# A change to a kernel

A Trainium2 kernel in Tile. Each change is traced through the code before it is run; then its result is given, and at the end why.

## The inputs

From the reference program:

~~~python
D_MODEL = 1024
BATCH = 1
SEQ = 512
DEPTH = 2
N_MIXERS = 2
BLOCK_Q = 128
EPS = 1e-6
FOX_HEADS = 16
FOX_HEAD_DIM = D_MODEL // FOX_HEADS
FOX_IN = 3 * D_MODEL + FOX_HEADS
FORGET_BIAS_INIT = 3.0
MLA_HEADS = 16
MLA_Q_RANK = 384
MLA_KV_RANK = 256
MLA_NOPE_DIM = 64
MLA_ROPE_DIM = 32
MLA_V_DIM = 64
MLA_QK_DIM = MLA_NOPE_DIM + MLA_ROPE_DIM
MLA_IN = MLA_Q_RANK + MLA_KV_RANK + MLA_ROPE_DIM
ROPE_THETA = 10000.0
N_GROUPS = 4
EXPERTS_PER_GROUP = 4
N_EXPERTS = N_GROUPS * EXPERTS_PER_GROUP
TOP_K_IN_GROUP = 2
D_EXPERT = 256
N_FOX_LAYERS = (DEPTH + 1) // 2
N_MLA_LAYERS = DEPTH // 2
kernel_name = "fox_mla_hier_moe_adaln_trunk"
~~~

The reference program's inputs, by name, type and shape:

~~~text
x: float32 [1, 512, 1024]
c: float32 [1, 1024]
positions: int32 [1, 512]
w_ada: float32 [2, 1024, 6144]
b_ada: float32 [2, 6144]
mix_norm: float32 [2, 1024]
ffn_norm: float32 [2, 1024]
fox_w_in: float32 [1, 1024, 3088]
fox_b_f: float32 [1, 16]
fox_q_norm: float32 [1, 64]
fox_k_norm: float32 [1, 64]
fox_w_out: float32 [1, 1024, 1024]
mla_w_in: float32 [1, 1024, 672]
mla_q_lat_norm: float32 [1, 384]
mla_kv_lat_norm: float32 [1, 256]
mla_w_uq: float32 [1, 384, 1536]
mla_w_ukv: float32 [1, 256, 2048]
mla_q_norm: float32 [1, 96]
mla_k_norm: float32 [1, 96]
mla_w_out: float32 [1, 1024, 1024]
moe_w_grp: float32 [2, 1024, 4]
moe_b_grp: float32 [2, 4]
moe_w_rt: float32 [2, 1024, 16]
moe_b_rt: float32 [2, 16]
moe_w_gate: float32 [2, 16, 1024, 256]
moe_w_up: float32 [2, 16, 1024, 256]
moe_w_down: float32 [2, 16, 256, 1024]
~~~

## The kernel

This version passes the check below. Parts that the changes do not touch are left out, as marked.

~~~python
import math
from contextlib import ExitStack
import numpy as np
import concourse.bass as bass
import concourse.tile as tile
from concourse import mybir
F32 = mybir.dt.float32
F32R = mybir.dt.float32r
BF16 = mybir.dt.bfloat16
I32 = mybir.dt.int32
AF = mybir.ActivationFunctionType
OP = mybir.AluOpType
# ... lines 13 to 15 left out
P = 128
D = 1024
S = 512
NT = S // P
KC = D // P
# ... lines 21 to 24 left out
N_EXP = 16
D_EXP = 256
CAP = 100
N_OVF = 10
FOX_LAG = 2
MLA_LAG = 4
QR, KVR, RD = 384, 256, 32
QKD = 96
THETA = 10000.0
XE, PLACE = 3, 4
MRAW2, MRAW3 = (2, 1), 2
NRAW, NSP = 8, 4
W0, W1, WE = ("fadg", "fadg"), ("ddgg", "ddgg"), "dddg"
GB = 16
NFIRST = 2
HPOOL = (1, 3)
# ... lines 41 to 46 stand in the diff
    def __init__(self, ctx, tc, io):
        self.ctx, self.tc, self.nc, self.io = ctx, tc, tc.nc, io
    def setup(self):
        ctx, tc, nc = self.ctx, self.tc, self.nc
        pool = lambda name, bufs=1, **k: ctx.enter_context(tc.tile_pool(name=name, bufs=bufs, **k))
        self.const = pool("const")
        self.small = pool("small", 2)
        self.wraw = pool("wraw", NRAW)
        self.wsp = pool("wsp", NSP)
        self.psum = pool("psum", 1, space=PSUM)
        self.dram = pool("dram", 1, space=DRAM)
        c = self.const
        jp = self.wraw.tile([P, P], I32, name="jp", tag="wraw")
        nc.gpsimd.iota(jp, pattern=[[1, P]], base=0, channel_multiplier=-1)
        self.ident = c.tile([P, P], F32, name="ident")
        nc.vector.tensor_scalar(self.ident, jp, 0.0, None, op0=OP.is_equal)
# ... lines 63 to 71 left out
        nc.vector.tensor_scalar(self.ranks[1], self.ranks[3], -2.0, 1.0, op0=OP.mult, op1=OP.add)
        nc.vector.memset(self.ranks[2], -1.0)
        self.prow = c.tile([P, 1], F32, name="prow")
        nc.gpsimd.iota(self.prow, pattern=[[0, 1]], base=0, channel_multiplier=1,
                       allow_small_or_imprecise_dtypes=True)
        self.first32 = c.tile([P, 1], F32, name="first32")
        nc.vector.tensor_reduce(self.first32, self.ident[:, 0:P:32], axis=AX.X, op=OP.add)
        self.eps = c.tile([P, 1], F32, name="eps")
        nc.vector.memset(self.eps, EPS)
    def ps(self, tag, shape=(P, 512)):
        bufs = {"mm": 2, "s": 2, "pt": 2, "pv": 1, "ad": 1}[tag]
        return self.psum.tile([P, 512], F32, name="ps_" + tag, tag=tag, bufs=bufs)
    def mm3(self, out, lhs, rhs, start, stop):
        mm = self.nc.tensor.matmul
        (lh, ll), (rh, rl) = lhs, rhs
        mm(out, lh, rh, start=start, stop=False)
        mm(out, lh, rl, start=False, stop=False)
        mm(out, ll, rh, start=False, stop=stop)
    def split(self, shape, src, name, eng=None, pool=None):
        hi, lo = (pool.tile(shape, F32R, name=name + a) if pool else
                  self.wsp.tile(shape, F32R, name=name + a, tag="w" + a) for a in "hl")
        self.nc.scalar.copy(hi, src)
        (eng or self.nc.vector).tensor_sub(lo, src, hi.bitcast(F32))
        return hi, lo
    def rsqrt(self, ssq, n, inv_n, name, add=None):
        nc, sm = self.nc, self.small
        y = sm.tile([P, n], F32, name="rsy" + name)
        nc.scalar.activation(y, ssq, AF.Ln, bias=self.eps if add is None else add, scale=inv_n)
        nc.scalar.activation(y, y, AF.Exp, scale=-0.5)
        v = sm.tile([P, n], F32, name="rsv" + name)
        nc.vector.tensor_scalar(v, ssq, inv_n, EPS if add is None else add, op0=OP.mult, op1=OP.add)
# ... lines 103 to 105 left out
        nc.vector.scalar_tensor_tensor(y, t, 1.5, y, op0=OP.add, op1=OP.mult)
# ... lines 107 to 111 left out
    def cond(self):
# ... lines 113 to 115 left out
        cs = c.tile([P, KC], F32, name="csil")
        nc.scalar.activation(cs, cc, AF.Silu)
        self.crep = c.tile([P, KC, 32], F32, name="crep")
        nc.vector.tensor_copy(self.crep, cs.unsqueeze(2).to_broadcast([P, KC, 32]))
    def ada_load(self, i, pair, k):
        out = []
        for u in range(2):
            w = self.wraw.tile([P, D], F32, name="wraw", tag="wraw")
            self.nc.sync.dma_start(w, _ap(self.io["w_ada"], i * D * 6 * D + k * P * 6 * D + (2 * pair + u) * D,
                                          [[6 * D, P], [1, D]]))
            out.append(w)
        return out
    def advance(self, work):
        while work:
            if next(work[0], self) is not self:
                return
            work.pop(0)
    def ada(self, i, pair, rows):
        nc, sm = self.nc, self.small
        bias, norm = (self.wraw.tile([P, 512], F32, name=f"ab{u}", tag="wraw") for u in range(2))
        nc.sync.dma_start(bias, _ap(self.io["b_ada"], i * 6 * D + pair * 2 * D, [[512, 4], [0, 32], [1, 512]]))
        if pair != 1:
            g0 = 64 if pair == 0 else 0
            src = self.io["mix_norm" if pair == 0 else "ffn_norm"]
            nc.sync.dma_start(norm[g0:g0 + 64], _ap(src, i * D, [[512, 2], [0, 32], [1, 512]]))
        p = self.ps("ad")
        nxt = self.ada_load(i, pair, 0)
        for k in range(KC):
            ws, nxt = nxt, self.ada_load(i, pair, k + 1) if k + 1 < KC else None
            for g in range(4):
                nc.tensor.matmul(p[32 * g:32 * g + 32, :], self.crep[:, k, :],
                                 ws[g // 2][:, (g % 2) * 512:(g % 2) * 512 + 512],
# ... lines 148 to 152 left out
        if pair != 1:
            r = out[g0:g0 + 64]
            nc.vector.scalar_tensor_tensor(r, r, 1.0, norm[g0:g0 + 64], op0=OP.add, op1=OP.mult)
        rows[i, pair] = self.dram.tile([4, 512], F32, name=f"arows{i}{pair}")
        nc.sync.dma_start(rows[i, pair], out[0:P:32, :])
    def ada_first(self, pool):
        nc = self.nc
        bias, norm = (pool.tile([P, 2, 256], F32, name=f"ab{u}") for u in range(2))
        for half in range(2):
            part = lambda name, u: _ap(self.io[name], u * D + half * 512, [[256, 2], [0, 32], [1, 256]])
# ... lines 163 to 166 left out
            for k in range(KC):
                w = self.wraw.tile([P, 2, 512], F32, name="wraw", tag="wraw")
                nc.sync.dma_start(w, _ap(self.io["w_ada"], k * P * 6 * D + half * 512, [[6 * D, P], [D, 2], [1, 512]]))
# ... lines 170 to 175 left out
            rows = pool.tile([P, 256], F32, name=f"arows{half}")
            nc.vector.tensor_add(rows, p, bias[:, half, :])
            r = rows[64:]
            nc.vector.scalar_tensor_tensor(r, r, 1.0, norm[64:, half, :], op0=OP.add, op1=OP.mult)
            t = self.ps("pt").rearrange("p (c r) -> p c r", c=4)[:, 0:2, :]
            for c in range(2):
                nc.tensor.transpose(t[:, c, :], rows[:, c * P:(c + 1) * P], self.ident)
# ... lines 183 to 185 left out
    def bcast(self, pool, rows, u, name):
        t = pool.tile([P, D], F32, name=name)
        self.nc.sync.dma_start(t[0:1, :], _ap(rows, u * D, [[0, 1], [1, D]]))
        self.nc.gpsimd.partition_broadcast(t, t[0:1, :])
        return t
    def rms(self, xt, junk, table=False):
# ... lines 192 to 211 left out
    def first_rows(self, pool, x, hT, begin):
# ... lines 213 to 215 left out
        for t in range(NT):
            xt = x[t]
# ... lines 218 to 223 left out
        for half in range(2):
# ... lines 225 to 234 left out
            begun = next(begin)
# ... lines 236 to 240 left out
            pair = tuple(pool.tile([P, 13, P], F32R, name=f"pt{x}{b}") for x in "hl")
# ... lines 242 to 261 left out
    def prob_T(self, pr, i, PT):
# ... lines 263 to 266 left out
        sl = (slice(None), slice(i, 4 * i + 1, 3), slice(None))
# ... lines 268 to 330 left out
    def fox_begin(self, hT, pool):
        nc = self.nc
        mm = nc.tensor.matmul
        ps = [self.ps("mm" if t < 2 else "s") for t in range(NT)]
        f = self.ps("ad")
        ws, wfs = {}, None
        def rows(t, ks):
# ... lines 338 to 360 left out
    def fox_weights(self, pr, units=range(4)):
        W = 3 * D + H
        out = []
        for u in units:
            raw = self.wraw.tile([P, 2, 3, P], F32, name="wraw", tag="wraw")
# ... lines 366 to 373 left out
        p = self.ps("mm")
# ... lines 375 to 377 left out
    def fox_norm(self, p, t, qn, V2, pool):
# ... lines 379 to 383 left out
        nc.vector.tensor_reduce(ssq, sq, axis=AX.X, op=OP.add)
# ... lines 385 to 388 left out
        nc.scalar.copy(V2[:, t, :, 0:HD], pv)
        nc.vector.tensor_sub(V2[:, t, :, HD:], pv, V2[:, t, :, 0:HD].bitcast(F32))
    def fox_stack(self, qn, g2, pool, slots):
        nc = self.nc
        QS, KH = (slots.tile([P, 2, 512], F32R, name=n, tag=n, bufs=2) for n in ("QS", "KH"))
        KL = pool.tile([P, 512], F32R, name="KL", tag="KL", bufs=2)
        for u in range(2):
# ... lines 396 to 398 left out
            for e in range(2):
                a = slice(e * HD, (e + 1) * HD)
                b = slice((1 - e) * HD, (2 - e) * HD)
                hi = (QS if u == 0 else KH)[:, e, :]
                nc.scalar.activation(hi[a, :], p[a, :], AF.Copy, scale=g2[a, u:u + 1])
                lo = QS[b, e, :] if u == 0 else KL[a, :]
                nc.vector.scalar_tensor_tensor(lo, p[a, :], g2[a, u:u + 1], hi[a, :].bitcast(F32),
# ... lines 406 to 409 left out
    def fox(self, hT, begun, oT, pool, slots, fills):
# ... lines 411 to 413 left out
        def proj(pr, product):
            qn = slots.tile([P, NT, 256], F32, name="qn", tag="qn", bufs=1)
            V2 = slots.tile([P, NT, 2, 2 * HD], F32R, name="V2", tag="V2", bufs=3)
# ... lines 417 to 420 left out
            yield self.fox_stack(qn, self.foxg, pool, slots), V2
        def attend(pr, st, fill):
            (QS, KH, KL), V2 = st
            for e in range(2):
                h = 2 * pr + e
                a = slice(e * HD, (e + 1) * HD)
                negc = pool.tile([P, 512], F32, name="negc", tag="negc", bufs=1)
                nc.sync.dma_start(negc, _ap(cumd, h * S, [[0, P], [1, S]]))
# ... lines 429 to 441 left out
        ps, f, early = begun
        cumd = self.forget(f, pool)
        state = {0: [x for x in proj(0, ps.__getitem__)][-1]}
        def steps():
            for pr in range(H // 2):
                nxt = None
                if pr + 1 < H // 2:
                    ws = self.fox_weights(pr + 1) if pr else early
                    nxt = proj(pr + 1, lambda t, ws=ws: self.fox_proj(ws, hT, t))
                    next(nxt)
                def fill(n, nxt=nxt, pr=pr):
# ... lines 453 to 456 left out
                    if n % 2 and pr > 0:
                        self.advance(fills)
                yield from attend(pr, state.pop(pr), fill)
        self.pipeline(steps(), FOX_LAG)
    def rope_tables(self, pool):
# ... lines 462 to 477 left out
        nc.vector.tensor_scalar(k, ang, 1.0 / (2 * math.pi), magic, op0=OP.mult, op1=OP.add)
        nc.vector.tensor_single_scalar(k, k, -magic, op=OP.add)
# ... lines 480 to 482 left out
        for cc in (c1, c2, c3):
            nc.vector.scalar_tensor_tensor(ang, k, -cc, ang, op0=OP.mult, op1=OP.add)
# ... lines 485 to 490 left out
        nc.vector.tensor_scalar(cos, cos, -1.0, math.pi / 2, op0=OP.mult, op1=OP.add)
        self.last_sin = nc.scalar.activation(cos, cos, AF.Sin)
        return cos, sin
    def mla_prep(self, tables, pool, tmp):
# ... lines 495 to 498 left out
        for u, name in enumerate(("mla_q_norm", "mla_k_norm")):
            sc = -(QKD ** -0.5) if u == 0 else 1.0
            row = tmp.tile([P, RD], F32, name=f"mgr{u}")
            nc.sync.dma_start(row, _ap(io[name], HD, [[0, P], [1, RD]]))
            if u == 0:
                nc.vector.tensor_single_scalar(row, row, sc, op=OP.mult)
# ... lines 505 to 508 left out
                nc.vector.tensor_single_scalar(col[0:HD, :], col[0:HD, :], sc, op=OP.mult)
            T = [pool.tile([P, NT, 2, half], F32, name=f"mt{u}{v}") for v in range(2)]
            gb = lambda a: row[:, a * half:(a + 1) * half].unsqueeze(1).to_broadcast([P, NT, half])
            nc.vector.tensor_mul(T[0][:, :, 0, :], cos, gb(0))
            nc.vector.tensor_mul(T[0][:, :, 1, :], cos, gb(1))
            nc.vector.scalar_tensor_tensor(T[1][:, :, 0, :], sin, -1.0, gb(1), op0=OP.mult, op1=OP.mult)
            nc.vector.tensor_mul(T[1][:, :, 1, :], sin, gb(0))
            out.append((T, col))
        return out
    def rope(self, pool, x, n, T, eng):
        half = RD // 2
        t = pool.tile([P, n, 2, half], F32, name="ropet", tag="ropet", bufs=1)
        eng.tensor_mul(t[:, :, 0, :], x[:, :, 1, :], T[1][:, :, 0, :])
        eng.tensor_mul(t[:, :, 1, :], x[:, :, 0, :], T[1][:, :, 1, :])
        eng.tensor_mul(x, x, T[0])
        return eng.tensor_add(x, x, t)
    def mla_begin(self, rows):
        nc = self.nc
        W = QR + KVR + RD
        SH, G = self.columns(self.const, rows, 0, "SH1"), self.columns(self.const, rows, 1, "G1")
        shd = self.dram.tile([1, W], F32, name="shd")
        out = []
        for c0, n, per in ((0, QR, 2), (QR, KVR + RD, 3)):
            ps = self.ps("pv")
            raws, ws = [], []
            for k0 in range(0, KC, per):
                kn = min(per, KC - k0)
                raw = self.wraw.tile([P, kn, n], F32, name="wraw", tag="wraw")
                nc.sync.dma_start(raw, _ap(self.io["mla_w_in"], k0 * P * W + c0, [[W, P], [P * W, kn], [1, n]]))
                for k in range(k0, k0 + kn):
                    g = slice(k % 4 * 32, k % 4 * 32 + 32)
                    nc.tensor.matmul(ps[g, :n], SH[:, k:k + 1].to_broadcast([P, 32]), raw[:, k - k0, :], start=(k < 4),
                                     stop=(k >= 4), tile_position=(0, k % 4 * 32), skip_group_check=True)
                raws.append((raw, k0, kn, n))
                if c0 == 0:
                    ws += self.gain_split(raws.pop(), G, self.wsp)
            r = self.small.tile([P, 512], F32, name="arows", bufs=1)
            nc.scalar.copy(r[:, :n], ps[:, :n])
            ps = self.ps("pv")
            nc.tensor.matmul(ps[0:1, :n], self.first32, r[:, :n], start=True, stop=True)
            nc.vector.tensor_copy(r[0:1, :n], ps[0:1, :n])
            nc.sync.dma_start(shd[:, c0:c0 + n], r[0:1, :n])
            out.append(ws or raws)
        return out, G, shd
    def gain_split(self, part, G, pool, **bufs):
        nc = self.nc
        raw, k0, kn, n = part
        hi, lo = (pool.tile([P, kn, n], F32R, name="wl" + a, tag="w" + a, **bufs) for a in "hl")
        for a in range(kn):
            g = G[:, k0 + a:k0 + a + 1]
            nc.scalar.activation(hi[:, a, :], raw[:, a, :], AF.Copy, scale=g)
# ... lines 560 to 566 stand in the diff
                    for n, r in (("cqT", QR), ("kvT", KVR)))
        kr = lat.tile([P, NT, RD], F32, name="kr")
        krs = lat.tile([P, NT], F32, name="krs")
# ... lines 570 to 578 stand in the diff
                nc.vector.tensor_sub(hT[1][sl], p, hT[0][sl].bitcast(F32))
            ri = lat.tile([P, 1], F32, name=f"xr{t}")
            junk = pool.tile([P, D], BF16, name="hj", tag="hj")
            nc.vector.tensor_copy(ri, self.rms(xt, junk, t == 0))
            rs.append(ri)
        for c0, n, dst, gname, rank in ((0, QR, cqT, "mla_q_lat_norm", QR),
                                        (QR, KVR + RD, kvT, "mla_kv_lat_norm", KVR)):
            gain = pool.tile([P, rank], F32, name="latg", tag="latg", bufs=2)
            nc.sync.dma_start(gain, _ap(io[gname], 0, [[0, P], [1, rank]]))
            shb = pool.tile([P, 384], F32, name="shb", tag="shb", bufs=2)
            nc.sync.dma_start(shb[:, :n], _ap(shd, c0, [[0, P], [1, n]]))
            ws = wq if c0 == 0 else [w for part in wkv for w in self.gain_split(part, G, pool, bufs=3)]
            for t in range(NT):
                ts = slice(t * P, t * P + P)
                p = self.ps("mm")
                for k in range(KC):
                    self.mm3(p[:, :n], [x[:, k, ts] for x in hT], ws[k], k == 0, k == KC - 1)
                pr = pool.tile([P, 384], F32, name="lpr", tag="lpr", bufs=2)
                nc.vector.scalar_tensor_tensor(pr[:, :n], p[:, :n], rs[t], shb[:, :n], op0=OP.mult, op1=OP.add)
# ... lines 598 to 610 left out
                for a in range(m):
                    nc.scalar.copy(dst[a][:, 0, ts], q[:, a, :])
                    nc.vector.tensor_sub(dst[a][:, 1, ts], q[:, a, :], dst[a][:, 0, ts].bitcast(F32))
        return cqT, kvT, kr, krs
    def mla_weights(self, g, eng):
# ... lines 616 to 618 left out
        for k0, kn in ((0, 2), (2, 1)):
            raw = self.wraw.tile([P, kn, 384], F32, name="wraw", tag="wraw")
            nc.sync.dma_start(raw, _ap(io["mla_w_uq"], k0 * P * WQ + g * 384, [[WQ, P], [P * WQ, kn], [1, 384]]))
            hi, lo = self.split([P, kn, 384], raw, "wq", eng)
            wq += [(hi[:, a, :], lo[:, a, :]) for a in range(kn)]
        raw = self.wraw.tile([P, 2, 512], F32, name="wraw", tag="wraw")
        nc.sync.dma_start(raw, _ap(io["mla_w_ukv"], g * 512, [[WK, P], [P * WK, 2], [1, 512]]))
        hi, lo = self.split([P, 2, 512], raw, "wkv", eng)
        return wq, [(hi[:, a, :], lo[:, a, :]) for a in range(2)]
    def mla_proj(self, ws, latents, Tq, t, qn, kn, V2, pool, eng, tag):
        nc, sm = self.nc, self.small
        cqT, kvT, kr, krs = latents
        wq, wk = ws
        half = RD // 2
        ts = slice(t * P, t * P + P)
        pq = self.ps("mm")
# ... lines 635 to 640 left out
        nc.scalar.copy(qn, pq[:, :384].rearrange("p (h d) -> p h d", d=QKD))
        nc.scalar.copy(V2[:, :, 0:HD], pk[:, :, HD:])
        nc.scalar.copy(kn[:, :, 0:HD], pk[:, :, 0:HD])
# ... lines 644 to 646 left out
        nc.scalar.activation(sq[:, :, QKD:], kn[:, :, 0:HD], AF.Square)
        ssq = sm.tile([P, 8], F32, name="ssq")
        nc.vector.tensor_reduce(ssq[:, 0:4], sq[:, :, 0:QKD], axis=AX.X, op=OP.add)
        nc.vector.tensor_reduce(ssq[:, 4:8], sq[:, :, QKD:], axis=AX.X, op=OP.add)
        nc.vector.tensor_scalar(ssq[:, 4:8], ssq[:, 4:8], krs[:, t:t + 1], None, op0=OP.add)
        r = self.rsqrt(ssq, 8, 1.0 / QKD, "q")
        eng.tensor_mul(qn, qn, r[:, 0:4].unsqueeze(2).to_broadcast([P, 4, QKD]))
        eng.tensor_mul(kn[:, :, 0:HD], kn[:, :, 0:HD], r[:, 4:8].unsqueeze(2).to_broadcast([P, 4, HD]))
        eng.tensor_mul(kn[:, :, HD:], kr[:, t, :].unsqueeze(1).to_broadcast([P, 4, RD]),
# ... lines 656 to 658 left out
    def mla(self, latents, prep, oT, pool, slots, fills):
        nc = self.nc
        kr = latents[2]
# ... lines 662 to 665 left out
        def proj(ws, engs, tag):
            out = [], [], []
            yield None
            for t in range(NT):
                qn = pool.tile([P, 4, QKD], F32, name="qn", tag="qn", bufs=8)
                kn = pool.tile([P, 4, QKD], F32, name="kn", tag="kn", bufs=8)
                if t % 2 == 0:
                    V4 = slots.tile([P, 2, 4, 2 * HD], F32R, name="V2", tag="V2", bufs=4)
                V2 = V4[:, t % 2]
                for a, b in zip(out, (qn, kn, V2)):
                    a.append(b)
                self.last_rope = self.mla_proj(ws, latents, Tq, t, qn, kn, V2, pool, engs[t % len(engs)], tag)
                yield None
            yield out
        def stack(st, hl):
            T = []
            for u, gain in enumerate((gq, gk)):
                p = self.ps("mm")
                for t in range(NT):
                    nc.tensor.transpose(p[:QKD, t * P:(t + 1) * P], st[u][t][:, hl, :], self.ident)
# ... lines 686 to 689 left out
                T.append((hi, lo))
# ... lines 691 to 695 left out
        def steps():
            for g in range(4):
                nxt = None
                if g < 3:
                    nxt = proj(weights.pop(g + 1), (nc.gpsimd,), "mm")
                    next(nxt)
                for hl in range(4):
                    h = 4 * g + hl
                    PT = PTs[h % len(PTs)]
                    for i in range(NT):
                        def first(i=i, h=h, hl=hl, g=g, nxt=nxt):
# ... lines 707 to 710 left out
                            if nxt and (hl, i) in POS:
                                next(nxt)
                                if (hl, i) == POS[-1]:
# ... lines 714 to 718 left out
                            if (hl, i) in FPOS:
                                self.advance(fills)
                            return r
                        def second(pr_, i=i, h=h, g=g, hl=hl, PT=PT):
# ... lines 723 to 736 left out
    def proj_out(self, pool, oS, wsrc, g1, x_in, after, finish):
# ... lines 738 to 742 left out
        for c in range(2):
            ws = []
            for u in range(4):
                raw = self.wraw.tile([P, 2, 512], F32, name="wraw", tag="wraw")
                nc.sync.dma_start(raw, _ap(wsrc, 2 * u * P * D + c * 512, [[D, P], [P * D, 2], [1, 512]]))
                ws.append(self.split([P, 2, 512], raw, "wo", nc.gpsimd if u % 2 else None))
            cs = slice(c * 512, (c + 1) * 512)
            for t in range(NT):
                p = self.ps("mm")
# ... lines 752 to 756 left out
                y = pool.tile([P, 512], F32, name="yo", tag="yo", bufs=2)
# ... lines 758 to 761 left out
    def moe_const(self):
# ... lines 763 to 774 left out
        nc.gpsimd.iota(self.i16, pattern=[[1, N_EXP]], base=0, channel_multiplier=0,
                       allow_small_or_imprecise_dtypes=True)
# ... lines 777 to 779 left out
        nc.gpsimd.iota(self.slot0, pattern=[[1, CAP]], base=0, channel_multiplier=0,
                       allow_small_or_imprecise_dtypes=True)
        row = c.tile([1, P], BF16, name="tokp")
        nc.gpsimd.iota(row, pattern=[[1, P]], base=0, channel_multiplier=0, allow_small_or_imprecise_dtypes=True)
        self.toks = []
        for sign, ones in ((-1.0, self.ranks[2]), (1.0, self.ranks[0])):
            base = c.tile([1, NT, N_EXP], BF16, name=f"tok{sign}")
# ... lines 787 to 790 left out
    def router_weights(self, layer, SH, G, pool):
        nc, io = self.nc, self.io
        NR = 4 + N_EXP
        raw = pool.tile([P, KC, NR], F32, name="wr")
# ... lines 795 to 809 left out
    def moe_token(self, x, G, SH, wr, lg, t, pool):
        nc = self.nc
        w, b = wr
        xT = pool.tile([P, KC, P], F32, name="xTr", tag="xTr", bufs=2)
# ... lines 814 to 820 left out
        rows = slice(t * P, (t + 1) * P)
# ... lines 822 to 825 left out
    def moe_last(self, x, G, SH, wr, lg, pool):
# ... lines 827 to 829 left out
        rows = slice(t * P, S)
# ... lines 831 to 833 left out
        for half in range(2):
            cs = slice(half * 512, half * 512 + 512)
            h.append(pool.tile([P, 512], F32, name="hh", tag="yo", bufs=2))
            xT = pool.tile([P, KC, P], F32, name="xTr", tag="xTr", bufs=2) if half else \
# ... lines 838 to 852 left out
        for half in range(2):
            cs = slice(half * 512, half * 512 + 512)
# ... lines 855 to 860 left out
    def dispatch(self, lg, mp, pool, tmp):
        nc = self.nc
        V = nc.vector
        T = lambda name, shape, dt=F32: pool.tile(list(shape), dt, name=name)
# ... lines 865 to 869 left out
        d, before = tmp.tile(b5, F32, name="rd"), T("rbf", [P, 5 * NT, 4])
# ... lines 871 to 881 left out
        before = before.rearrange("p (t g) j -> p t g j", t=NT)
        tok = lambda p: p[:, 0:NT * N_EXP].rearrange("p (t e) -> p t e", t=NT)
        diff, rest = tok(self.ps("pt")), tok(self.ps("pt"))
        own = lambda c, n: A[:, c:c + 1, :].to_broadcast([P, n, N_EXP])
        for out, tri, terms in ((diff, 1, self.toks[0]), (rest, 3, self.toks[1])):
            mm = [(out, a, b) for a, b in terms] + [(out, self.ranks[tri], A)]
            for c in range(NT):
                if c < NT - 1 and tri == 1:
                    mm.append((out[:, c + 1:, :], self.ranks[0], own(c, NT - 1 - c)))
                if c:
                    mm.append((out[:, 0:c, :], self.ranks[2 if tri == 1 else 0], own(c, c)))
            for n, (o, a, b) in enumerate(mm):
                nc.tensor.matmul(o, a, b, start=(n == 0), stop=(n == len(mm) - 1), skip_group_check=True)
        rk = mp.tile([P, NT, N_EXP], F32, name="rk1")
        V.tensor_mul(rk, diff, A)
        V.tensor_add(rk, rk, rest)
        yield rk
        cnt = self.ps("pt")[:, 0:N_EXP]
# ... lines 900 to 906 left out
        V.tensor_reduce(s, eg, axis=AX.X, op=OP.add)
# ... lines 908 to 911 left out
        m1, m2, oh, we = T("m1", b4), T("m2", b4), T("oh1", b44), T("we", b44)
        V.tensor_reduce(m1, le, axis=AX.X, op=OP.max)
        V.tensor_single_scalar(oh, ex, 0.5, op=OP.is_lt)
        V.scalar_tensor_tensor(we, oh, -3.0e38, le, op0=OP.mult, op1=OP.add)
# ... lines 916 to 918 left out
        V.tensor_single_scalar(m1, m2, 1.0, op=OP.add)
# ... lines 920 to 922 left out
        V.tensor_mul(we, oh, bc3(m1))
        V.scalar_tensor_tensor(oh, ex, 1.0, bc3(m2), op0=OP.is_equal, op1=OP.mult)
        V.tensor_add(we, we, oh)
# ... lines 926 to 930 left out
        ce = T("ce", [P, N_EXP])
        V.tensor_copy(ce, cnt)
        nt, tm, end = T("nt", [P, N_EXP]), T("ntm", [P, N_EXP]), mp.tile([P, N_EXP], F32, name="ovend")
        V.tensor_single_scalar(nt, ce, CAP + 0.5, op=OP.is_gt)
        for a in range(2, (S - 1) // CAP + 1):
            V.tensor_single_scalar(tm, ce, a * CAP + 0.5, op=OP.is_gt)
            V.tensor_add(nt, nt, tm)
        V.tensor_tensor_scan(end, self.one16, nt, 0.0, OP.mult, OP.add)
        base = mp.tile([P, N_EXP], F32, name="ovbase")
        V.tensor_sub(base, end, nt)
        novf = mp.tile([P, 1], I32, name="novf")
        V.tensor_copy(novf, end[:, N_EXP - 1:N_EXP])
        yield end, base, novf
    def slots(self, rk, aux, pool, name, bufs=1):
        nc = self.nc
        V = nc.vector
        oh = pool.tile([P, NT, CAP], BF16, name="oh", tag="oh" + name, bufs=bufs)
        V.tensor_tensor(oh, self.slot0.unsqueeze(1).to_broadcast([P, NT, CAP]),
                        rk.unsqueeze(2).to_broadcast([P, NT, CAP]), op=OP.is_equal)
        q = self.picked(oh, aux)
        gi = pool.tile([CAP, 1], I32, name="gi", tag="gi" + name, bufs=GB if bufs > 1 else 1)
        self.placed = V.tensor_single_scalar(gi, q[:, 0:1], S / 2, op=OP.add)
        return gi, self.weights(q[:, 1:], pool, name, bufs) if aux.shape[-1] > 1 else None, oh
    def picked(self, oh, aux):
        n = aux.shape[-1]
        q = self.ps("pv")
        for t in range(NT):
            self.nc.tensor.matmul(q[:CAP, 0:n], oh[:, t, :], aux[:, t, :], start=(t == 0), stop=(t == NT - 1))
        return q[:CAP, 0:n]
    def weights(self, parts, pool, name, bufs=1):
        w = pool.tile([CAP, 1], F32, name="sw", tag="sw" + name, bufs=bufs)
        self.nc.vector.tensor_reduce(w, parts, axis=AX.X, op=OP.add)
        return w
    def load_up(self, gate, up, pool):
        out = []
        for u in range(4):
            raw = pool.tile([P, 2, 512], F32, name="wraw")
            for b, w in enumerate((gate, up)):
                self.nc.sync.dma_start(raw[:, :, b * 256:(b + 1) * 256],
                                       w[u * 256:(u + 1) * 256, :].rearrange("(k p) f -> p k f", p=P))
            out.append(raw)
        return out
    def load_down(self, down, pool):
        out = []
        for u in range(2):
            raw = pool.tile([P, D], F32, name="wraw", kind=1)
            self.last_down = self.nc.sync.dma_start(raw, down[u * P:(u + 1) * P, :])
            out.append(raw)
        return out
    def moe_load(self, layer, ring, raws, downs):
        wg, wu, wd = (self.io[n] for n in ("moe_w_gate", "moe_w_up", "moe_w_down"))
        for e in range(N_EXP + 1):
            if e < N_EXP:
                raws.append(self.load_up(wg[layer, e], wu[layer, e], ring))
            if e > 0:
                downs.append(self.load_down(wd[layer, e - 1], ring))
            yield
    def split_down(self, raw, held=(None, None)):
        hi, lo = (p.tile([P, D], F32R, name="wd" + x, tag="wd" + x, bufs=2) for p, x in zip(self.wdp, "hl"))
        with self.after(held[0]):
            self.nc.scalar.copy(hi, raw)
        with self.after(held[1]):
            self.nc.vector.tensor_sub(lo, raw, hi.bitcast(F32))
        return hi, lo
    def expert_split(self, raws, eng=None, pool=None):
        return [self.split([P, 2, 512], r, "we", eng, pool) for r in raws]
    def after(self, ins):
        return self.tc.issue_after(ins.ins) if ins else ExitStack()
    def gather(self, gi, xe):
        return self.nc.gpsimd.indirect_dma_start(
            out=xe, out_offset=None, in_=self.hd, in_offset=bass.IndirectOffsetOnAxis(ap=gi, axis=0),
            bounds_check=S - 1, oob_is_err=True)
    def expert_in(self, xe, pool):
        nc = self.nc
        xT = tuple(pool.tile([P, KC, CAP], F32R, name="xT" + x, tag="xT" + x, bufs=2) for x in "hl")
        for half in range(2):
            p = self.ps("pt").rearrange("p (k t) -> p k t", k=4)[:, :, :CAP]
            for k in range(4):
                nc.tensor.transpose(p[:, k, :], xe[:, (half * 4 + k) * P:(half * 4 + k + 1) * P],
                                    self.ident[:CAP, :CAP])
            sl = (slice(None), slice(half * 4, half * 4 + 4), slice(None))
            h = nc.scalar.copy(xT[0][sl], p)
            l = nc.vector.tensor_sub(xT[1][sl], p, xT[0][sl].bitcast(F32))
        self.fed = h, l
        return xT
    def expert_up(self, ws, xT, w, pool):
        nc = self.nc
        p = self.ps("s")[:CAP]
        for k in range(KC):
            self.mm3(p, [x[:, k, :] for x in xT], [x[:, k % 2, :] for x in ws[k // 2]], k == 0, k == KC - 1)
        a = pool.tile([CAP, D_EXP], F32, name="sil", tag="sil", bufs=2)
# ... lines 1022 to 1028 stand in the diff
            nc.tensor.transpose(q[:, k, :], a[:, k * P:(k + 1) * P], self.ident[:CAP, :CAP])
        ws, parts = ws
        hT = pool.tile([P, 2, CAP], F32, name="hT", tag="hT", bufs=2)
        nc.scalar.copy(hT, q)
        hs = tuple(pool.tile([P, CAP], F32R, name="hs" + x, tag="hs" + x, bufs=2) for x in "hl")
        nc.scalar.copy(hs[0], q[:, 0, :])
        nc.vector.tensor_sub(hs[1], q[:, 0, :], hs[0].bitcast(F32))
        y = pool.tile([CAP, D], F32, name="ye", tag="ye", bufs=2)
        for c in range(2):
            cs = slice(c * 512, (c + 1) * 512)
            p = self.ps("mm")[:CAP]
# ... lines 1040 to 1053 stand in the diff
                self.gathered = self.gather(gi[e], xes[e])
        placed = []
        for e in range(PLACE):
            with self.after(placed[-2] if e > 1 else None):
                place(e, 1)
            placed.append(self.placed)
            if e < XE - 1:
                fetch(e)
        self.placed = placed[XE - 2]
        ep = yield
        q = self.ps("pv")[:CAP, 0:3 * PLACE].rearrange("p (e c) -> p e c", c=3)
        for e in range(PLACE):
            for t in range(NT):
                self.nc.tensor.matmul(q[:, e, :], oh[e][:, t, :], self.aux[:, t, e, 1:], start=(t == 0),
                                      stop=(t == NT - 1), skip_group_check=True)
        f = ep.tile([CAP, PLACE], F32, name="sw0")
        self.nc.vector.tensor_reduce(f, q, axis=AX.X, op=OP.add)
        for e in range(PLACE):
            w[e] = f[:, e:e + 1]
        ws = {0: []}
        for u, x in enumerate(W0[lay]):
            with self.after({"f": None, "a": self.last_add, "d": placed[XE - 2], "g": self.gathered}[x]):
                ws[0].append(self.split([P, 2, 512], raws[0][u], "we", None if x == "d" else self.nc.gpsimd))
        for e in range(N_EXP + 1):
            if e < N_EXP:
                while len(raws) < N_EXP and len(raws) < e + AHEAD or len(downs) <= e:
                    next(loads, None)
                if e not in ws:
                    ws[e] = [self.split([P, 2, 512], w, "we", self.nc.gpsimd if x == "g" else None)
                             for w, x in zip(raws[e], W1[lay] if e == 1 else WE)]
                fetch(e + XE - 1)
                place(e + PLACE)
                for a in ((0, 1) if e == 0 else (e + 1,)):
                    if a < N_EXP:
                        xT[a] = self.expert_in(xes[a], ep)
                if e == 0:
                    held = self.fed
# ... lines 1091 to 1097 stand in the diff
        V = nc.vector
        n = nc.values_load(novf[0:1, 0:1], min_val=0, max_val=N_OVF)
        with tc.If(n > 0):
            it = mp.tile([P, 1], F32, name="ovit")
            V.memset(it, 0.0)
            with tc.For_i(0, n, 1):
                T = lambda name, shape, dt=F32: mp.tile(list(shape), dt, name="ov" + name)
                m, ej, oh, off = T("m", [P, N_EXP]), T("e", [P, 1]), T("oh", [P, N_EXP]), T("off", [P, 1])
                V.tensor_scalar(m, end, it, None, op0=OP.is_le)
                V.tensor_reduce(ej, m, axis=AX.X, op=OP.add)
                ei = T("ei", [P, 1], I32)
                V.tensor_copy(ei, ej)
                V.tensor_scalar(oh, self.i16, ej, None, op0=OP.is_equal)
                V.tensor_mul(m, oh, base)
                V.tensor_reduce(off, m, axis=AX.X, op=OP.add)
                V.tensor_sub(off, it, off)
                V.tensor_scalar(off, off, float(CAP), float(CAP), op0=OP.mult, op1=OP.add)
                V.tensor_single_scalar(it, it, 1.0, op=OP.add)
                sel = T("sel", [P, NT, N_EXP])
                V.tensor_mul(sel, rk1, oh.unsqueeze(1).to_broadcast([P, NT, N_EXP]))
                rk = T("rk", [P, NT])
                V.tensor_reduce(rk, sel, axis=AX.X, op=OP.add)
                V.tensor_scalar(rk, rk, off, None, op0=OP.subtract)
                new, turn = T("new", [P, NT]), T("turn", [P, NT])
                V.tensor_single_scalar(new, rk, -0.5, op=OP.is_gt)
                V.tensor_scalar(turn, rk, CAP - S - 0.5, float(S), op0=OP.is_lt, op1=OP.mult)
                V.tensor_add(rk, rk, turn)
                pa = T("pa", [P, NT, 4, N_EXP])
                V.tensor_mul(pa, self.aux.rearrange("p t e c -> p t c e"),
                             oh.unsqueeze(1).unsqueeze(1).to_broadcast([P, NT, 4, N_EXP]))
                af = T("af", [P, NT, 4])
                V.tensor_reduce(af, pa, axis=AX.X, op=OP.add)
# ... lines 1130 to 1132 left out
                gi, w, _ = self.slots(rk, ab, mp, "v")
                ev = nc.values_load(ei[0:1, 0:1], engines=[mybir.EngineType.SP], min_val=0, max_val=N_EXP - 1)
                one = lambda a: a[layer][bass.ds(ev, 1)].rearrange("e k f -> (e k) f")
                ws = self.expert_split(self.load_up(one(io["moe_w_gate"]), one(io["moe_w_up"]), raw), None, sp)
                down = self.load_down(one(io["moe_w_down"]), raw)
                xe = xp.tile([CAP, D], F32, name="xe", tag="xe", bufs=XE)
                self.gather(gi, xe)
                a = self.expert_up(ws, self.expert_in(xe, mp), w, mp)
                self.expert_down(a, (down, self.split_down(down[0])), gi, g2, mp)
class Ring:
    def __init__(self, *slots):
        self.slots, self.at = list(slots), [0, 0]
    def tile(self, shape, dtype, name, kind=0):
        turn = self.slots[kind]
        pool, tag, bufs = turn[self.at[kind] % len(turn)]
        self.at[kind] += 1
        return pool.tile(shape, dtype, name=name, tag=tag, bufs=bufs)
def body(ctx, tc, io, out):
    K = Trunk(ctx, tc, io)
    nc = tc.nc
    K.setup()
# ... lines 1154 to 1160 left out
    rows = {}
    outs = lambda: [oo.pool.tile([P, 2, S], F32, name=f"oT{u}", tag="oT", bufs=4) for u in range(4)]
    two = lambda pool: tuple(pool.tile([P, KC, S], F32R, name="hT" + a) for a in "hl")
    x_in = x2
    for layer in range(2):
        if layer == 0:
            sl = Pool("slots0")
            hp = Pool("hT0")
            hT = two(hp.pool)
            with tc.tile_pool(name="nrm0", bufs=1) as nm:
                K.cond()
                tables = K.rope_tables(nm)
                xs = K.first_load(nm, x2)
                prep = K.mla_prep(tables, K.const, nm)
                begun = K.first_rows(nm, xs, hT, K.fox_begin(hT, nm))
            K.moe_const()
            oo = Pool("o0", "right")
            oT = outs()
            with tc.tile_pool(name="fox", bufs=1) as fp:
                K.fox(hT, begun, oT, fp, sl.pool, [K.ada(0, 1, rows), K.ada(0, 2, rows), K.ada(1, 0, rows)])
        else:
            oo = Pool("o1", "right")
            oT = outs()
            sl = Pool("slots1")
# ... lines 1185 to 1191 stand in the diff
            hT = two(hp.pool)
        K.split_o(oT, hT)
        mo = Pool(f"moe{layer}", "right")
        g2 = K.bcast(mo.pool, rows[layer, 2], 1, "g2")
        a, o, w = lambda tag, n: (sl.pool, tag, n), (oo.pool, "oT", 4), (K.wraw, "wraw", NRAW)
        if layer == 0:
            v, q, k = a("V2", 3), a("QS", 2), a("KH", 2)
            ring = Ring([v, a("qn", 1), o, o, o, v, w, w, w, w, w, w, w, w, o, v], [q, k, q, k])
        else:
            l, v = a("lt", 5), a("V2", 4)
            ring = Ring([l] * 5 + [w] * 8, [v] * 4 + [o] * 4)
        K.hd = K.dram.tile([S, D], F32, name=f"hd{layer}")
        K.xd = out.rearrange("b s d -> (b s) d") if layer else K.dram.tile([S, D], F32, name="xd")
        rt = Pool(f"rt{layer}", "right")
        g1 = rt.pool.tile([P, D], F32, name="g1")
        nc.sync.dma_start(g1, _ap(rows[layer, 1], 0, [[0, P], [1, D]]))
        SH2, G2 = K.bcast(rt.pool, rows[layer, 1], 1, "SH2"), K.bcast(rt.pool, rows[layer, 2], 0, "G2")
        wr = K.router_weights(layer, K.columns(rt.pool, rows[layer, 1], 1, "SH2c"),
                              K.columns(rt.pool, rows[layer, 2], 0, "G2c"), rt.pool)
        lg = mo.pool.tile([P, NT, 4 + N_EXP], F32, name="lg")
        K.proj_out(rt.pool, hT, io["mla_w_out" if layer else "fox_w_out"], g1, x_in,
                   lambda t, x: K.moe_token(x, G2, SH2, wr, lg, t, rt.pool),
                   lambda x: K.moe_last(x, G2, SH2, wr, lg, rt.pool))
        hp.close()
        mraw2 = Pool(f"mrawb{layer}")
        ring.slots[1] += [(mraw2.pool, "wraw", MRAW2[layer])] * MRAW2[layer]
        xe = Pool(f"xe{layer}")
        raws, downs = [], []
        loads = K.moe_load(layer, ring, raws, downs)
        for _ in range(NPRE):
# ... lines 1222 to 1228 stand in the diff
        rt.close()
        mraw3 = Pool(f"mrawc{layer}", "right")
        K.wdp = (xe.pool, mraw3.pool)
        ring.slots[1 - layer] += [(mraw3.pool, "wraw", MRAW3)] * MRAW3
        with tc.tile_pool(name=f"ex{layer}", bufs=1, side="right") as ex:
            work.send(ex)
            if layer == 0:
                with K.after(K.last_down):
                    begun = K.mla_begin(rows[1, 0])
            again = [u for u in ring.slots[0] + ring.slots[1] if u[0] in (sl.pool, oo.pool)]
            K.overflow(layer, rk, *further, g2, xe.pool, ex,
                       Ring([(mraw3.pool, "wraw", MRAW3)] * MRAW3, [(mraw2.pool, "wraw", MRAW2[layer])] * MRAW2[layer]),
                       Ring(again[:8]))
        xe.close()
        mraw2.close()
        mraw3.close()
        mo.close()
        oo.close()
        sl.close()
        x_in = K.xd
_INS = ["x", "c", "positions", "w_ada", "b_ada", "mix_norm", "ffn_norm", "fox_w_in", "fox_b_f", "fox_q_norm",
        "fox_k_norm", "fox_w_out", "mla_w_in", "mla_q_lat_norm", "mla_kv_lat_norm", "mla_w_uq", "mla_w_ukv",
        "mla_q_norm", "mla_k_norm", "mla_w_out", "moe_w_grp", "moe_b_grp", "moe_w_rt", "moe_b_rt", "moe_w_gate",
        "moe_w_up", "moe_w_down"]
def kernel(**inputs):
# ... lines 1254 to 1257 left out
    for name in _INS:
        a = np.ascontiguousarray(inputs[name])
        arrays[f"in_{name}_dram"] = a
        io[name] = nc.dram_tensor(f"in_{name}_dram", a.shape, mybir.dt.from_np(a.dtype), kind="ExternalInput").ap()
    out = nc.dram_tensor("out_0_dram", (1, S, D), F32, kind="ExternalOutput").ap()
# ... lines 1263 to 1266 left out
~~~

## The check

Each version is built for the chip and then run in the instruction-level simulator with its race detector on. The run must end, and the outputs must be finite and agree with the reference within bounds. A version can fail by a data race, a semaphore race, a deadlock, NaN or inf, wrong values, a read of memory that it has not written, or a refusal by the build. The simulator fills memory that was never written with NaN and refuses most reads of bytes that still belong to an earlier tile. Tile gives a tile its slot at its first write; tiles of one tag take their slots in the order in which the code first writes them, while other ready work may be reordered; a deadlock over slots is found when the kernel is built. The race detector takes semaphore waits and drains, with what follows from them, as order. Queue order serves between TensorE's matmuls and transposes, except in the row-tile case below; on another engine it does not order a compute instruction's write after an earlier compute instruction's read, whatever the distance. It also counts as data races, when nothing orders them, two engines on one PSUM bank and 32-partition quadrant, reads included; two matmuls from different row tiles of one tiling mode into one bank and quadrant; and two Pool instructions in which different Q7 cores both read or both write the same 16 partitions, the cores being counted from each operand's start partition. A wait on an engine's compute instruction covers its earlier compute instructions. Most reads of SBUF or PSUM bytes last written under another tensor's name are refused, padding included.

## Change 1, to the kernel above

~~~diff
--- before.py
+++ after.py
@@ -41,6 +41,7 @@
 POS = ((0, 1), (0, 3), (1, 1), (1, 3))
 FPOS = ((1, 3), (2, 1), (2, 3), (3, 1), (3, 3))
 NPRE, AHEAD = 3, 3
+KEPT = (2, 0)
 def _ap(t, offset, ap):
     return bass.AP(tensor=t.tensor, offset=t.offset + offset, ap=ap)
 class Trunk:
@@ -560,7 +561,7 @@
             nc.vector.scalar_tensor_tensor(lo[:, a, :], raw[:, a, :], g, hi[:, a, :].bitcast(F32),
                                            op0=OP.mult, op1=OP.subtract)
         return [(hi[:, a, :], lo[:, a, :]) for a in range(kn)]
-    def mla_latents(self, x, begun, lat, pool, slots, fills):
+    def mla_latents(self, x, kept, begun, lat, pool, slots, fills):
         nc, sm, io = self.nc, self.small, self.io
         (wq, wkv), G, shd = begun
         cqT, kvT = ([slots.tile([P, 2, 512], F32R, name=f"{n}{a}", tag="lt", bufs=5) for a in range(r // P)]
@@ -570,9 +571,17 @@
         hT = tuple(pool.tile([P, KC, S], F32R, name="xT" + a) for a in "hl")
         rs = []
         for t in range(NT):
-            self.advance(fills)
             xt = pool.tile([P, D], F32, name="xl", tag="xl", bufs=2)
             nc.sync.dma_start(xt, x[t * P:(t + 1) * P, :])
+            self.advance(fills)
+            for c in range(2):
+                cs = slice(c * 512, (c + 1) * 512)
+                p = self.ps("s")
+                mm = [(oh[:, t * P:(t + 1) * P], y[:, cs]) for oh, parts in kept for y in parts]
+                for n, (a, b) in enumerate(mm):
+                    nc.tensor.matmul(p, a, b, start=(n == 0), stop=(n == len(mm) - 1))
+                nc.vector.tensor_add(xt[:, cs], xt[:, cs], p)
+            nc.sync.dma_start(x[t * P:(t + 1) * P, :], xt)
             for half, p in self.transposed(xt):
                 sl = (slice(None), slice(half * 4, half * 4 + 4), slice(t * P, t * P + P))
                 nc.scalar.copy(hT[0][sl], p)
@@ -1022,7 +1031,7 @@
         nc.scalar.activation(a, p[:, 0:D_EXP], AF.Silu)
         nc.vector.scalar_tensor_tensor(a, a, w, p[:, D_EXP:], op0=OP.mult, op1=OP.mult)
         return a
-    def expert_down(self, a, ws, gi, g2, pool):
+    def expert_down(self, a, ws, gi, g2, pool, at=None):
         nc = self.nc
         q = self.ps("ad")[:, 0:D_EXP].rearrange("p (k t) -> p k t", k=2)[:, :, :CAP]
         for k in range(2):
@@ -1040,14 +1049,30 @@
             self.mm3(p, hs, [x[:, cs] for x in parts], True, False)
             nc.tensor.matmul(p, hT[:, 1, :], ws[1][:, cs], start=False, stop=True)
             nc.vector.tensor_mul(y[:, cs], p, g2[:CAP, cs])
+        if at is not None:
+            parts = tuple(self.wraw.tile([CAP, D], F32R, name="yk" + x, tag="wraw") for x in "hl")
+            oh = self.wraw.tile([CAP, S], F32R, name="yo", tag="wraw")
+            nc.vector.tensor_scalar(oh, self.row, at, None, op0=OP.is_equal)
+            for c in range(2):
+                cs = slice(c * 512, (c + 1) * 512)
+                nc.scalar.copy(parts[0][:, cs], y[:, cs])
+                nc.vector.tensor_sub(parts[1][:, cs], y[:, cs], parts[0][:, cs].bitcast(F32))
+            return oh, parts
         nc.gpsimd.indirect_dma_start(
             out=self.xd, out_offset=bass.IndirectOffsetOnAxis(ap=gi, axis=0), in_=y, in_offset=None,
             bounds_check=S - 1, oob_is_err=True, compute_op=OP.add)
-    def moe(self, lay, rk, g2, loads, raws, downs, xp):
-        gi, oh, w, xes, xT, mid = {}, {}, {}, {}, {}, {}
+    def moe(self, lay, rk, g2, loads, raws, downs, xp, kept):
+        gi, oh, w, xes, xT, mid, at = {}, {}, {}, {}, {}, {}, {}
+        if KEPT[lay]:
+            self.row = xp.tile([CAP, S], BF16, name="row")
+            self.nc.gpsimd.iota(self.row, pattern=[[1, S]], base=-S // 2, channel_multiplier=0,
+                                allow_small_or_imprecise_dtypes=True)
         def place(e, n=4):
             if e < N_EXP:
                 gi[e], w[e], oh[e] = self.slots(rk[:, :, e], self.aux[:, :, e, 0:n], xp, "", PLACE + 2)
+                if e >= N_EXP - KEPT[lay]:
+                    at[e] = xp.tile([CAP, 1], F32, name="at", tag="at", bufs=KEPT[lay])
+                    self.nc.vector.tensor_single_scalar(at[e], gi[e], -S / 2, op=OP.add)
         def fetch(e):
             if e < N_EXP:
                 xes[e] = xp.tile([CAP, D], F32, name="xe", tag="xe", bufs=XE)
@@ -1091,7 +1116,8 @@
                 mid[e] = self.expert_up(ws[e], xT[e], w[e], ep)
             if e > 0:
                 parts = self.split_down(downs[e - 1][0], held if e < 3 else (None, None))
-                self.expert_down(mid[e - 1], (downs[e - 1], parts), gi[e - 1], g2, ep)
+                k = self.expert_down(mid[e - 1], (downs[e - 1], parts), gi[e - 1], g2, ep, at.get(e - 1))
+                kept += [k] if k else []
         yield
     def overflow(self, layer, rk1, end, base, novf, g2, xp, mp, raw, sp):
         nc, tc, io = self.nc, self.tc, self.io
@@ -1185,7 +1211,7 @@
             with tc.tile_pool(name="lat", bufs=1) as lat:
                 with tc.tile_pool(name="mlh", bufs=1) as mh:
                     fills = [K.ada(1, 1, rows), K.ada(1, 2, rows)]
-                    latents = K.mla_latents(x_in, begun, lat, mh, sl.pool, fills)
+                    latents = K.mla_latents(x_in, kept, begun, lat, mh, sl.pool, fills)
                 with tc.tile_pool(name="mla", bufs=1) as mp:
                     K.mla(latents, prep, oT, mp, sl.pool, fills)
             hp = Pool("hT1")
@@ -1222,7 +1248,8 @@
             next(loads)
         route = K.dispatch(lg, mo.pool, xe.pool, rt.pool)
         rk = next(route)
-        work = K.moe(layer, rk, g2, loads, raws, downs, xe.pool)
+        kept = []
+        work = K.moe(layer, rk, g2, loads, raws, downs, xe.pool, kept)
         next(work)
         with K.after(K.placed):
             further = next(route)
~~~

### Trace

1. Hunks in order.
 - `KEPT = (2, 0)`: layer 0 keeps the last two experts' outputs, layer 1 none.
 - `mla_latents` takes `kept`. Each of its four `t` trips loads `xt`, advances `fills`, runs one-hot matmuls into a `ps("s")` bank, adds that to `xt`, and stores `xt` back to `x` (which is `K.xd`).
 - `expert_down` gains `at`. When it is given, three tiles of tag `wraw` are made (`ykh`, `ykl` [100, 1024], `yo` [100, 512]) and the scatter is skipped.
 - `moe` makes `self.row` (BF16 [100, 512]) and `at[e]` in `xp`, passes `at.get(e - 1)` and collects `kept`.
 - `body` makes `kept = []` and passes it both ways.

2. Which experts are kept? `if e >= N_EXP - KEPT[lay]:` gives e = 14 and 15 in layer 0. In layer 1 the test is e >= 16 inside `e < N_EXP`, never true, so `bufs=0` is never used. `expert_down` for 14 is called on trip e = 15 and for 15 on trip e = 16. For e = 0 to 13 `at.get` is None, so those scatter as before; `overflow` also leaves `at` None. Layer 1 calls `mla_latents` before `kept = []` is run again, so it receives layer 0's list of two entries.

3. Is the one-hot exact? `base=-S // 2` parses as (-512)//2 = -256, so `row` runs -256..255; every one of these fits in BF16's eight significant bits. `at` is `gi` minus 256 in fp32, exact. `oh` compares them, so column j is 1 where j equals the token. `row` is written by the iota on all 100 partitions ahead of its readers. The values are right.

4. Are the matmul operands legal? `oh[:, t*128:(t+1)*128]` is F32R [100, 128] stationary, `y[:, cs]` F32R [100, 512] moving, output [128, 512] fp32, exactly one 2 KiB bank. K = 100 agrees on both sides. `nc.vector.tensor_add(xt[:, cs], xt[:, cs], p)` has one PSUM input, within the one-PSUM-input limit of the Trainium skill's PSUM page. Four matmuls per group with start on the first and stop on the last. Each kept token is added hi plus lo, so the sum equals the dropped scatter.

5. Does the store race with other accesses of `xd`? The load of `xt` reads rows t*128.., which the layer 0 scatters and the overflow scatters write; the store rewrites the same rows. These are tracked DRAM accesses of one tensor, for which Tile draws the dependencies and semaphores. No unordered pair is seen here.

6. How long do the kept tiles hold `wraw` slots? The pool is `pool("wraw", NRAW)` with NRAW = 8, and the new tiles pass no `bufs`, so all share those 8. Two experts times three tiles is 6. Every trip t = 0..3 reads `oh` and both `parts` of both experts, so all six are released only after the t = 3 matmuls in layer 1's `mla_latents`. Six of eight slots are held from the end of `moe` onward.

7. Who asks for `wraw` in between? After `work.send(ex)`, which writes the kept tiles, comes `begun = K.mla_begin(rows[1, 0])`. Its first pass (c0 = 0, per = 2) makes four raws at k0 = 0, 2, 4, 6; each is passed at once to `gain_split(raws.pop(), ...)`, so two free slots serve them in turn. Its second pass (c0 = 384, per = 3) makes raws at k0 = 0, 3, 6, that is three. There `raws.append((raw, k0, kn, n))` is not popped, and `out.append(ws or raws)` hands them on as `wkv`. Their final reader is `for part in wkv for w in self.gain_split(part, G, pool, bufs=3)` in `mla_latents`, written after the t loop.

8. Count: 6 + 3 = 9 against 8. The third raw (k0 = 6, kn = 2) finds slots with six kept tiles and raws k0 = 0 and 3. The two raws are not released until `gain_split` behind the second latent pass. So its DMA has to wait for one of these eight to be released; a kept tile is released only after the t = 3 one-hot matmuls. Before the change the three raws alone fitted in eight.

9. Is that only a wait, cured by reordering? Other ready work may be moved ahead, so the question is whether the one-hot matmuls can be reached without the third raw. They write `self.ps("s")`. Between `mla_begin` and `mla_latents` stands `K.overflow`, whose `expert_up` also does `p = self.ps("s")[:CAP]`; tiles of one tag are first written in code order, so the overflow's `s` tile comes first.

10. What does the overflow body need? `gi, w, _ = self.slots(rk, ab, mp, "v")` calls `picked`, with `q = self.ps("pv")`, and `gi` feeds the gather that feeds `expert_up`. Tag `pv` has one buffer (`"pv": 1`). In code order the `pv` tiles of `mla_begin` come before it: the second pass's accumulator takes k = 0..7, where k = 6 and 7 read the third raw, and it is read by `nc.scalar.copy(r[:, :n], ps[:, :n])`; then a further `pv` tile follows from `r`. The overflow's `pv` cannot be first written until these are done and released.

11. Closing the ring: third raw waits for a slot to be released; the kept tiles' release waits for the one-hot matmuls; their `s` tile follows the overflow's `s` tile; that follows the overflow's `pv` tile; that follows `mla_begin`'s `pv` accumulator; that needs the third raw. A second edge leads the same way: the `xt` load reads `xd`, which the overflow's scatter writes, and `xt`'s `tensor_add` is what frees the `s` banks for later trips. The overflow being inside `tc.If` does not help, since the block is scheduled as a unit whatever the count is at run time.

12. Could the second raw set get a slot some other way? The `ring` entries `w` of layer 0 are raw weights of earlier experts, already read by their splits, so they are not among the nine. `fills` asks for more `wraw` tiles (`ada`'s `bias` and `ada_load`), but these come later in tag order and only lengthen the queue. Nothing printed frees a kept tile early.

13. Remaining place: the moved `self.advance(fills)` only shifts the `ada` step behind the `xt` load; its omitted lines do not bear on the ring.

14. Weighing: the one-hot arithmetic, operand shapes and DRAM order hold up. The slot count of nine in eight, with the `pv` and `s` tag orders closing a cycle, holds on every schedule and would be met when the kernel is built. The forecast is a deadlock over `wraw` slots.

Verdict before the run: it deadlocks (chance of passing: 5 in 100).

### Result

The version deadlocked.

~~~text
DeadlockException: Deadlock detected!
Tile wraw_6317 (needed by I-6318, InstDMACopy from kernel.py::538) is waiting for a slot of tag 'wraw' (without tag= or offset=, a tile's tag is its name) of pool 'wraw' (bufs=8); all of that tag's slots are held by wraw_6307, wraw_6312, ykh_6212, ykh_6246, ykl_6213, ykl_6247, yo_6214, yo_6248.
If the tiles on a line above must be live at the same time, raise bufs= for their tag or give some of them another tag.
  line 1290, in kernel: with tile.TileContext(nc, schedule_with_timeline_sim=True) as tc, ExitStack() as ctx:
~~~

## Trying a fix

Steps 6 to 11 found it: wraw_6317 is the third unsplit raw of `mla_begin`; wraw_6307 and wraw_6312 are the first two, and ykh, ykl, yo twice fill bufs=8. One slot must go: both 2 KiB one-hots fit one 4 KiB slot, leaving five kept tiles.

~~~diff
--- before.py
+++ after.py
@@ -1052,5 +1052,8 @@
         if at is not None:
             parts = tuple(self.wraw.tile([CAP, D], F32R, name="yk" + x, tag="wraw") for x in "hl")
-            oh = self.wraw.tile([CAP, S], F32R, name="yo", tag="wraw")
+            at, u = at
+            if u == 0:
+                self.hot = self.wraw.tile([CAP, 2, S], F32R, name="yo", tag="wraw")
+            oh = self.hot[:, u, :]
             nc.vector.tensor_scalar(oh, self.row, at, None, op0=OP.is_equal)
             for c in range(2):
@@ -1072,6 +1075,7 @@
                 gi[e], w[e], oh[e] = self.slots(rk[:, :, e], self.aux[:, :, e, 0:n], xp, "", PLACE + 2)
                 if e >= N_EXP - KEPT[lay]:
-                    at[e] = xp.tile([CAP, 1], F32, name="at", tag="at", bufs=KEPT[lay])
-                    self.nc.vector.tensor_single_scalar(at[e], gi[e], -S / 2, op=OP.add)
+                    v = xp.tile([CAP, 1], F32, name="at", tag="at", bufs=KEPT[lay])
+                    self.nc.vector.tensor_single_scalar(v, gi[e], -S / 2, op=OP.add)
+                    at[e] = v, e - N_EXP + KEPT[lay]
         def fetch(e):
             if e < N_EXP:
~~~

Five kept tiles and three raws make eight, so `mla_begin` can finish and the overflow's `pv` and `s` tiles follow. No SBUF is added. The margin is zero: the `ada` tiles of `fills` wait for the t = 3 matmuls, which need no later `wraw` tile in the printed lines. The remaining risks are a hidden `wraw` user in left-out lines and a second fault in the store or matmuls behind the deadlock. Chance of passing: 77 in 100.

The patched version passed the check.

The run confirms that eight `wraw` tiles, five kept and three raws, suffice: the build ends and the outputs agree with the reference, though the patched version was not run on a chip. It cures the fault and keeps both experts' outputs. The margin of zero remains, so `ada` tiles from `fills` wait until a kept tile or a raw is released. The try named only the t = 3 matmuls, but `gain_split` on the three raws reads nothing of the one-hot loop and may be reordered ahead of those matmuls, so a raw may free the first slot. The pass bears out that the `ada` tiles can wait.

## Why change 1 failed

The deciding rule has two parts: by the check's description, tiles of one tag are first written in code order; and, as the message shows, a tile waits while all slots of its tag are held, each until its tile's last use. Before the change the three unsplit raws were the only `wraw` tiles held across `K.overflow` in the printed lines, so no raw waited for a reader written behind `K.overflow`. The message does not name what stops the one-hot matmuls coming first; by the first part of the rule, the order of the `pv` and `s` tiles does.

On a chip. The build stops while the instructions are being ordered, so no program exists and nothing reaches a chip.

The trace in hindsight. Step 8 decided it: "6 + 3 = 9 against 8". It is wrong in "not released until `gain_split` behind the second latent pass": that call stands at the head of the second trip of the `c0` loop, after the first trip and before its own `t` loop. The count is unaffected. Step 13 spoke of lines that are left out, "its omitted lines do not bear on the ring"; the message fits it, since no `ada` tile is among the eight holders. The results settle the slot count: the build found no order out of nine, and the patched version passes with eight. Step 14's "holds on every schedule" rests, for the kept tiles, on the `pv` and `s` chain of steps 9 to 11, which follows from the printed code and the order of tiles within a tag; neither run names that chain.

To carry over. When a change keeps tiles alive in a shared tag across later code, add them to every tile of that tag which that code holds at once, and check whether their last reader can run before the extra tile is written.
